# A change to a kernel

A Trainium2 kernel in Tile. Each change is traced through the code before it is run; then its result is given, and at the end why.

## The inputs

From the reference program:

~~~python
D_MODEL = 1024
BATCH = 1
SEQ = 1024
DEPTH = 1
DEC_BATCH = 8
DEC_SEQ = 4
PAST_LEN = 512
PAGE_SIZE = 128
A_HEADS = 8
A_HEAD_DIM = 64
A_WIDTH = A_HEADS * A_HEAD_DIM
Q_BLOCK = 128
B_HEADS = 4
B_HEAD_DIM = 128
B_WIDTH = B_HEADS * B_HEAD_DIM
CONV_W = 4
MLSTM_CHUNK = 64
D_FF = 4 * D_MODEL
N_MOD = 6
RMS_EPS = 1e-6
NEG_INF = -1e30
kernel_name = 'fox_mlstm_hybrid_step'
_drawn_inputs = setup_inputs
def setup_inputs(seed: int = 0) -> dict:
    key = jax.random.key(seed)
    ks = jax.random.split(key, 32)
    f32 = jnp.float32
    n_pages = PAST_LEN // PAGE_SIZE
    n_used = DEC_BATCH * n_pages
    n_phys = n_used + n_used // 4
    n_in = _n_in()
    def nrm(k, shape, s):
        return jax.random.normal(k, shape, f32) * s
    page_table = jax.random.permutation(ks[0], n_phys)[:n_used].reshape(DEC_BATCH, n_pages).astype(jnp.int32)
    return {
        'x_prompt': nrm(ks[1], (BATCH, SEQ, D_MODEL), 1.0),
        'x_sample': nrm(ks[2], (DEC_BATCH, DEC_SEQ, D_MODEL), 1.0),
        'cache_k': nrm(ks[3], (DEPTH, n_phys, PAGE_SIZE, A_HEADS, A_HEAD_DIM), 1.0),
        'cache_v': nrm(ks[4], (DEPTH, n_phys, PAGE_SIZE, A_HEADS, A_HEAD_DIM), 1.0),
        'cache_logf': jax.nn.log_sigmoid(2.0 + nrm(ks[5], (DEPTH, n_phys, PAGE_SIZE, A_HEADS), 1.0)),
        'page_table': page_table,
        'state_C': nrm(ks[6], (DEPTH, DEC_BATCH, B_HEADS, B_HEAD_DIM, B_HEAD_DIM), 0.3),
        'state_n': nrm(ks[7], (DEPTH, DEC_BATCH, B_HEADS, B_HEAD_DIM), 0.3),
        'state_m': nrm(ks[8], (DEPTH, DEC_BATCH, B_HEADS), 1.0),
        'state_conv': nrm(ks[9], (DEPTH, DEC_BATCH, CONV_W - 1, 2 * B_WIDTH), 1.0),
        'c_prompt': nrm(ks[10], (BATCH, D_MODEL), 1.0),
        'c_sample': nrm(ks[11], (DEC_BATCH, D_MODEL), 1.0),
        'w_ada': nrm(ks[12], (DEPTH, D_MODEL, N_MOD * D_MODEL), 0.5 * D_MODEL ** -0.5),
        'b_ada': nrm(ks[13], (DEPTH, N_MOD * D_MODEL), 0.02),
        'g_pre_mix': 1.0 + nrm(ks[14], (DEPTH, D_MODEL), 0.02),
        'g_post_mix': 1.0 + nrm(ks[15], (DEPTH, D_MODEL), 0.02),
        'g_pre_mlp': 1.0 + nrm(ks[16], (DEPTH, D_MODEL), 0.02),
        'g_post_mlp': 1.0 + nrm(ks[17], (DEPTH, D_MODEL), 0.02),
        'w_in': nrm(ks[18], (DEPTH, D_MODEL, n_in), D_MODEL ** -0.5),
        'b_fox_f': 2.0 + nrm(ks[19], (DEPTH, A_HEADS), 0.5),
        'b_ml_i': nrm(ks[20], (DEPTH, B_HEADS), 0.1),
        'b_ml_f': jnp.linspace(3.0, 6.0, B_HEADS, dtype=f32)[None, :] + nrm(ks[21], (DEPTH, B_HEADS), 0.1),
        'conv_w': nrm(ks[22], (DEPTH, CONV_W, 2 * B_WIDTH), CONV_W ** -0.5),
        'conv_b': nrm(ks[23], (DEPTH, 2 * B_WIDTH), 0.02),
        'w_proj_a': nrm(ks[24], (DEPTH, A_WIDTH, D_MODEL), A_WIDTH ** -0.5),
        'w_proj_b': nrm(ks[25], (DEPTH, B_WIDTH, D_MODEL), B_WIDTH ** -0.5),
        'w_out': nrm(ks[26], (DEPTH, D_MODEL, D_MODEL), D_MODEL ** -0.5),
        'w_up': nrm(ks[27], (DEPTH, D_MODEL, D_FF), D_MODEL ** -0.5),
        'w_down': nrm(ks[28], (DEPTH, D_FF, D_MODEL), D_FF ** -0.5),
    }
def setup_inputs(seed=0):
    import zlib
    import numpy as np
    out = dict(_drawn_inputs(seed))
    spreads = {}
    factors = {'cache_logf': 2.725, 'g_post_mix': 22.652, 'g_pre_mlp': 96.44, 'g_post_mlp': 114.016}
    for name, (base, spread) in spreads.items():
        noise = np.random.default_rng([zlib.crc32(name.encode()), seed]).standard_normal(out[name].shape)
        drawn = base * np.exp(spread * noise) if base else spread * noise
        out[name] = __import__('jax').numpy.asarray(drawn.astype(out[name].dtype))
    for name, factor in factors.items():
        out[name] = (out[name] * factor).astype(out[name].dtype)
    return out
~~~

## The kernel

This version passes the check below. Parts that the changes do not touch are left out, as marked.

~~~python
from contextlib import ExitStack, contextmanager, nullcontext
import concourse.bass as bass
import concourse.tile as tile
from concourse import mybir
from concourse.masks import make_identity
from concourse._compat import with_exitstack
F32 = mybir.dt.float32
F32R = mybir.dt.float32r
BF16 = mybir.dt.bfloat16
I32 = mybir.dt.int32
U32 = mybir.dt.uint32
AF = mybir.ActivationFunctionType
ALU = mybir.AluOpType
PSUM = bass.MemoryType.PSUM
DRAM = bass.MemoryType.DRAM
P = 128
D = 1024
NP = 1024
NB = 8
TD = 4
ND = NB * TD
T = NP + ND
CH = ((0, 352), (352, 704), (704, 1056))
TQ = 264
CQ = tuple((a, a + TQ) for a in range(0, T, TQ))
PRE = 4
NPC = 6
NW = 3
TCARGS = {"schedule_with_timeline_sim": True}
X_AT = (0, 1, 1, 1, 0, 0, 0, 6)
GW = 7
EV = ((1, 3),) * 3
CMF = (0,)
RP = (1, 3, 5, 7)
HAT = {5: (0,)}
HO = ((0, 0), (1, 0), (0, 1), (1, 1), (0, 2), (1, 2))
AW = 2
AH, AD = 8, 64
BH, BD = 4, 128
PAST = 512
PAGES = 4
KEYS = PAST + ND
FF = 4096
EPS = 1e-6
NEG = -1e30
KSC = BD ** -0.5
SIG_ORDER = [16, 17, 18, 19] + list(range(16))
G1 = ((0, 1), (1, 2), (2, 3), (3, 4))
ORD = (("u", (0, 1), ((0, 3), (3, 4))), ("d", (0, 1), ()), ("u", (2,), G1), ("d", (2,), ()))
MD = (3, 2)
DH = 2
PRI = {'fd2': 1500, 'fb1': -200, 'fb2': 200, 'fd0': 800, 'fm1': 50, 'mg1': 100, 'fa3': 50, 'mdec': -100, 'mg0': -100, 'md0': 200, 'fd1': -500, 'fa1': 1500, 'ff': 200, 'fdz': 800, 'h00': -200, 'h11': -200, 'h21': 400, 'dx': 50, 'nx': -500}
DH0 = 1
FILL = {'b1': 'sss', 'a0': 'aaa', 'b2': 's', 'a1': '', 'b3': 'ss', 'a2': '', 'a3': 'sssassa', 'dz': 's', 'd0': 's', 'd1': 's', 'd2': '', 'd3': 'a', 'm0': 's', 'm1': 's', 'm2': 'aa', 'm3': 'asaaasaaasaaasaaasaaasaaasaaasaaasaaasaaasaaasaaasaaasaaasaaasaaasaaasaaasaaasaa', 'end': 'sasasasasasasasasasasasasasasasasasasasa'}
def _mark(nc, label):
    pass
@with_exitstack
def hybrid_kernel(ctx: ExitStack, tc: tile.TileContext, ins, outs):
    nc = tc.nc
    pe, act, dve, pool, sp = nc.tensor, nc.scalar, nc.vector, nc.gpsimd, nc.sync
    uid = [0]
    def tl(pl, shape, dt=F32, tag=None, bufs=None):
        uid[0] += 1
        tag = tag or f"u{uid[0]}"
        kw = {} if bufs is None else {"bufs": bufs}
        return pl.tile(list(shape), dt, name=f"{tag}_{uid[0]}", tag=tag, **kw)
    @contextmanager
    def prio(name):
        off = PRI.get(name, 0)
        tc.cur_priority += off
        yield
        tc.cur_priority -= off
    def P_(name, fn, *args):
        with prio(name):
            return fn(*args)
    def f(ap):
        return ap.bitcast(F32)
    def bc(ap, n):
        return ap.broadcast_to(list(ap.shape[:-1]) + [n])
    def tok_tiles(a, b):
        return [(t0, min(t0 + P, b)) for t0 in range(a, b, P)]
    def dram_rows(pr, sm_, t0, t1):
        m = min(max(t0, NP), t1)
        out = [(0, m - t0, pr[t0:m])] if t0 < NP else []
        if t1 > NP:
            out.append((m - t0, t1 - t0, sm_[m - NP:t1 - NP]))
        return out
    x_p = ins["x_prompt"].rearrange("a s d -> (a s) d")
# ... lines 89 to 95 left out
    w_pb = ins["w_proj_b"].rearrange("l k c -> (l k) c")
    w_out = ins["w_out"].rearrange("l k c -> (l k) c")
    w_up = ins["w_up"].rearrange("l k c -> (l k) c")
    w_dn = ins["w_down"].rearrange("l k c -> (l k) c")
# ... lines 100 to 115 left out
    cst = ctx.enter_context(tc.tile_pool(name="cst", bufs=1))
    dr = ctx.enter_context(tc.tile_pool(name="dr", bufs=1, space=DRAM))
    ps = ctx.enter_context(tc.tile_pool(name="ps", bufs=1, space=PSUM))
    work = ExitStack()
    wp = work.enter_context(tc.tile_pool(name="wp", bufs=2))
    fp_ = work.enter_context(tc.tile_pool(name="fp", bufs=1))
    hps = ExitStack()
    hp = hps.enter_context(tc.tile_pool(name="hp", bufs=1, side="right"))
    big = work.enter_context(tc.tile_pool(name="big", bufs=1))
    def slot(role, shape, dt=F32):
        uid[0] += 1
        n, w = {"Pt": (3, KEYS * 2), "PT": (2, T)}.get(role, (1, T))
        t = big.tile([P, w], dt, name=f"{role}_{uid[0]}", tag=role, bufs=n)
# ... lines 129 to 131 left out
        t = t[:shape[0], 0:m]
        if len(shape) == 3:
            t = t.rearrange("p (a b) -> p a b", b=shape[2])
        elif len(shape) == 4:
            t = t.rearrange("p (a b c) -> p a b c", b=shape[2], c=shape[3])
        return t
    PSB = {"g": 3, "s": 2, "t": 2, "o": 1}
    def bank(tag):
        return tl(ps, [P, 512], F32, "ps_" + tag, PSB[tag])
# ... lines 141 to 145 left out
    def load_x(i):
        xt = slot(("QA", "QB", "KA", "KB", "VA", "VB", "vT", "Pt", "Pt")[i], [P, D])
        for r0, r1, src in dram_rows(x_p, x_s, *ttl[i]):
            sp.dma_start(xt[r0:r1], src)
        return xt
    def ada_piece(i):
        return 1 - i // 2 % 2, i // 4, i % 2
    def load_ada(i):
        s_, q, kh = ada_piece(i)
# ... lines 155 to 160 left out
        wr = []
# ... lines 162 to 214 left out
    def split_w(shape, src, fil=False):
        nb = NW
        wr = tl(wp, shape, F32, "wr", nb)
        sp.dma_start(wr, src)
        wh = tl(wp, shape, F32R, "wh", nb)
        wl = tl(wp, shape, F32R, "wl", nb)
        lo_turn[0] += 1
        act.copy(wh, wr)
        (dve if lo_turn[0] % 2 else pool).tensor_sub(wl, wr, f(wh))
        return wh, wl
    def ada_finish(s, k0, n, msb, mod, pt):
        ptv = pt.rearrange("p (a b) -> p a b", b=9)
        for k in range(n):
            pe.matmul(ptv[:, k], msb[:, k * P:(k + 1) * P], sum4, start=True, stop=True)
        dve.tensor_tensor(mod[:, k0:k0 + n], ptv, bc(b_ada_c[:, s * 8 + k0:s * 8 + k0 + n].unsqueeze(2), 9), ALU.add)
# ... lines 230 to 232 left out
    def gain(mod, g, plus):
        dve.scalar_tensor_tensor(mod, mod, plus, bc(g.unsqueeze(2), 9), ALU.add, ALU.mult)
    def ada_first(i):
        s_, q, kh = ada_piece(i)
        wr = ada_w[i]
# ... lines 238 to 250 left out
    def norm_x(i):
        n = ttl[i][1] - ttl[i][0]
        xt = x_l[i]
        sq = slot("stg", [P, D])
        ss = tl(cst, [P, 1], F32, "xss", 3)
        act.activation(sq[:n], xt[:n], AF.Square, accum_out=ss[:n])
        vv = tl(cst, [P, 1], F32, "xvv", 3)
        dve.tensor_scalar(vv[:n], ss[:n], 1.0 / D, EPS, ALU.mult, ALU.add)
        rr = tl(cst, [P, 1], F32, "xrr", 3)
        pool.tensor_tensor(rr[:n], vv[:n], mhalf[:n], ALU.pow)
        dve.tensor_scalar(xt[:n], xt[:n], rr[:n], None, ALU.mult)
        xts.append(xt)
    H = []
# ... lines 264 to 291 left out
    def load_params():
        prow = slot("stg", [120, P])
        act.dma_start(prow[0:48], ins["b_ada"].rearrange("l (r p) -> (l r) p", p=P))
        for i, nm in enumerate(("g_pre_mix", "g_post_mix", "g_pre_mlp", "g_post_mlp")):
            act.dma_start(prow[48 + 8 * i:56 + 8 * i], ins[nm].rearrange("l (r p) -> (l r) p", p=P))
        act.dma_start(prow[80:112], ins["conv_w"].rearrange("l j (r p) -> (l j r) p", p=P))
        act.dma_start(prow[112:120], ins["conv_b"].rearrange("l (r p) -> (l r) p", p=P))
        pt = bank("t")
        pe.transpose(pt[:, :120], prow, ident[:120, :120])
        dve.tensor_copy(prm, pt[:, :120])
# ... lines 302 to 306 left out
        wr = tl(wp, [P, 8, 72], F32, "wr", NW)
# ... lines 308 to 310 left out
        wh = tl(wp, [P, 8, 72], F32R, "wh", NW)
        wl = tl(wp, [P, 8, 72], F32R, "wl", NW)
# ... lines 313 to 322 left out
        for _ in range(X_AT[i]):
# ... lines 324 to 332 left out
    for q, ci in HO:
        while len(xts) < min(9, 3 * ci + 3):
            P_("nx", norm_x, len(xts))
        if (ci, q) not in h_done:
            P_(f"h{ci}{q}", h_part, ci, q)
    def gemm(w, nk, rh, rl, evac, M=P, chunks=CH, bk="g", hook=None):
        wh, wl = w
        for a, b in chunks:
            acc = bank(bk)
            o = acc[:M, :b - a]
            for k in range(nk):
                pe.matmul(o, wh[:, k], rh(k, a, b), start=(k == 0), stop=False)
                pe.matmul(o, wh[:, k], rl(k, a, b), start=False, stop=False)
                last = pe.matmul(o, wl[:, k], rh(k, a, b), start=False, stop=(k == nk - 1))
                if hook:
                    hook(last.ins)
            evac(a, b, o)
    def parts(X):
        return (lambda k, a, b: X[a // 352][0][:, k, :b - a]), (lambda k, a, b: X[a // 352][1][:, k, :b - a])
    h_h, h_l = parts(H)
    def wcol(w, c0, nk=8, k0=0, n=P, fil=False):
        return split_w([P, nk, n], w[k0 * P:(k0 + nk) * P, c0:c0 + n].rearrange("(k p) c -> p k c", p=P), fil)
    def half(w, i):
        return tuple(x[:, :, i * P:(i + 1) * P] for x in w)
    def gemm_h(c0, evac):
        gemm(wcol(w_in, c0), 8, h_h, h_l, evac)
    op = work.enter_context(tc.tile_pool(name="op", bufs=1))
    oT = tl(op, [P, 4, T], F32, "oT", 1)
    dps = ExitStack()
    dp = dps.enter_context(tc.tile_pool(name="dp", bufs=1, side="right"))
# ... lines 363 to 369 left out
    def gather(dst, src, i, b):
        pool.indirect_dma_start(dst, None, src, bass.IndirectOffsetOnAxis(idx[:, i, b:b + 1], 0))
    _mark(nc, "gates")
    d_sg = tl(dr, [20, P, T], F32, "d_sg")
    def sig_unit(i):
        c0 = 3600 + i * P if i < 16 else 3088 + (i - 16) * P
        def evac(a, b, o):
            sg = tl(fp_, [P, 352], F32, "sgo", 2)
            act.activation(sg, o, AF.Sigmoid)
            sp.dma_start(d_sg[i, :, a:b], sg)
        gemm(wcol(w_in, c0, fil=True), 8, h_h, h_l, evac, bk="g")
    def ada_unit(s, q):
        for q2 in range(2):
            ada_quarter(s, q, q2, bank("g"))
    def ada_quarter(s, q, q2, acc):
        c0 = s * D + q * 512 + q2 * 256
        for kh in range(2):
            wr = tl(wp, [P, 4, 256], F32, "wr", NW)
            sp.dma_start(wr, w_ada[kh * 512:(kh + 1) * 512, c0:c0 + 256].rearrange("(k p) c -> p k c", p=P))
            for k in range(4):
                pe.matmul(acc[32 * k:32 * k + 32, 0:256], cs[:, kh * 4 + k], wr[:, k], start=kh == 0, stop=kh == 1)
        msb = tl(fp_, [P, 352], F32, "sgo", 2)[:, 0:256]
        act.copy(msb, acc[:, 0:256])
        ada_finish(s, 4 * q + 2 * q2, 2, msb, mods[s], acc[:, 256:274])
    sigs = [(sig_unit, i) for i in SIG_ORDER]
    adas = [(ada_unit, s_, q_) for s_ in (2, 3, 4, 5) for q_ in (0, 1)]
    def fill(at):
        for c in FILL[at]:
            lst = sigs if c == "s" else adas
            if lst:
                _mark(nc, "fill")
                u = lst.pop(0)
                with prio("f" + at):
                    u[0](*u[1:])
# ... lines 404 to 409 left out
    if True:
        LF = slot("Pt", [72, T])
        gemm(gate_w, 8, h_h, h_l, lambda a, b, o: act.activation(LF[:, a:b], o, AF.Identity, bias=bias), M=72)
        R = 36
        e = slot("Pt", [R, T])
        u = slot("Pt", [R, T])
        L = slot("nF", [R, T])
# ... lines 417 to 428 left out
        on = bc(one[:R, 0:1], NP)
        F = e[:, 0:NP]
# ... lines 431 to 433 left out
        CS = slot("stg", [72, T])
# ... lines 435 to 458 left out
    def dprep():
# ... lines 460 to 474 left out
        A = slot("PT", [P, T])
# ... lines 476 to 480 left out
        B = slot("PT", [P, T])
        LR = B[:64, 0:PAST + TD]
# ... lines 483 to 494 left out
    def qkv(fp):
# ... lines 496 to 500 left out
        QA = slot("QA", [P, NP], F32R)
        QB = slot("QB", [P, NP], F32R)
        def evac_q(a, b, o):
            e_ = min(b, NP)
            n = e_ - a
            act.activation(QA[0:64, a:e_], o[0:64, :n], AF.Copy, scale=0.125)
            act.activation(QB[64:128, a:e_], o[64:128, :n], AF.Copy, scale=0.125)
            dve.scalar_tensor_tensor(QA[64:128, a:e_], o[0:64, :n], 0.125, f(QA[0:64, a:e_]), ALU.mult, ALU.subtract)
            dve.scalar_tensor_tensor(QB[0:64, a:e_], o[64:128, :n], 0.125, f(QB[64:128, a:e_]), ALU.mult, ALU.subtract)
            if b > NP:
                act.activation(qd_h[:, fp], o[:, n:], AF.Copy, scale=0.125)
                dve.scalar_tensor_tensor(qd_l[:, fp], o[:, n:], 0.125, f(qd_h[:, fp]), ALU.mult, ALU.subtract)
# ... lines 513 to 516 left out
        KL = slot("KL", [P, NP], F32R)
        KA = slot("KA", [P, NP], F32R)
        KB = slot("KB", [P, NP], F32R)
# ... lines 520 to 548 left out
        VA = slot("VA", [P, 8, P], F32R)
        VB = slot("VB", [P, 8, P], F32R)
# ... lines 551 to 557 left out
    for fp in range(4):
        heads = nxt
        KL = heads[2]
        _mark(nc, f"attn{fp}")
        if True:
            for hd in range(2):
                Q, K, V = heads[hd]
# ... lines 565 to 625 left out
    if True:
        HK = KEYS // 2
        def dec_scores(g):
            QB = slot("raw", [P, 1024], F32R)
# ... lines 630 to 640 left out
            for b2 in range(2):
# ... lines 642 to 646 left out
                for ft in range(4):
# ... lines 648 to 650 left out
                    KT = slot("Pt", [P, 2, KEYS], F32R)
# ... lines 652 to 665 left out
        def dec_softmax(g, sA, sB, last):
# ... lines 667 to 682 left out
            PD = slot(("stg", "nF")[g % 2], [P, 5, 2, 64], F32R)
# ... lines 684 to 718 left out
        PD = P_("dx", dec_softmax, 0, *sc)
        with tc.issue_after(sc[2]):
            fill("dz")
        for g in range(4):
# ... lines 723 to 727 left out
            if g < 3:
                PD = P_("dx", dec_softmax, g + 1, *sc)
# ... lines 730 to 733 left out
    def merge_1(hook):
        _mark(nc, "merge")
        m1.extend(slot(r, [P, T]) for r in ("QB", "KA", "KB", "nF", "vT", "stg", "Pt", "Pt"))
# ... lines 737 to 742 left out
        def merge_a(ft):
            sp.dma_start(m1[ft], d_sg[ft])
            def evac(a, b, o):
                dve.tensor_tensor(m1[ft][:, a:b], o, m1[ft][:, a:b], ALU.mult)
            return evac
        for ft in range(8):
# ... lines 749 to 754 left out
    ms = mss.enter_context(tc.tile_pool(name="ms", bufs=1, side="right"))
    hb_ = []
    if True:
# ... lines 758 to 764 left out
        def conv(col0, r, role):
            xc = slot("stg", [P, 3 + NP])
            dve.memset(xc[:, 0:3], 0.0)
            def evac(a, b, o):
                e_ = min(b, NP)
                act.copy(xc[:, 3 + a:3 + e_], o[:, :e_ - a])
                if b > NP:
                    act.copy(xd[:, r, :, 3:3 + TD], o[:, e_ - a:].rearrange("p (b t) -> p b t", t=TD))
# ... lines 773 to 780 left out
        def mg(h):
# ... lines 782 to 784 left out
            vT = slot(roles[2], [P, NP])
            def evac(a, b, o):
                e_ = min(b, NP)
                act.copy(vT[:, a:e_], o[:, :e_ - a])
                if b > NP:
                    act.copy(qkd[:, 2, h], o[:, e_ - a:])
# ... lines 791 to 794 left out
        def mrec(h, qT, kT, vT):
# ... lines 796 to 809 left out
            E = slot("Pt", [P, 8, P])
# ... lines 811 to 840 left out
            C = None
            for c in range(8):
# ... lines 843 to 863 left out
                C = Cn
# ... lines 865 to 944 left out
        def mdec_heads():
            pkb, gw, wsb, nT, decay = (mdv[k] for k in ("pkb", "gw", "wsb", "nT", "decay"))
            for h in range(BH):
# ... lines 948 to 954 left out
                pe.transpose(pt[:ND, P:2 * P], kd, ident)
                pe.matmul(pt[:ND, 256:256 + ND], kd, qd, start=True, stop=True)
                act.copy(Vd[:, 0:P], pt[:ND, 0:P])
                kv = tl(mp, [ND, P + ND], F32, "kv", 2)
                act.copy(kv, pt[:ND, P:256 + ND])
                Ed = tl(mp, [ND, ND], F32, "Ed", 2)
                yield
                dve.scalar_tensor_tensor(Ed, pkb[:ND, 0, h], gw[:, 0, h:h + 1], mask_e, ALU.add, ALU.add)
                act.activation(Ed, Ed, AF.Exp)
# ... lines 964 to 968 left out
                po = bank("o")
                pe.matmul(po[:, 0:ND], Vd[:, 0:P], Ed, start=True, stop=False)
                for b in range(NB):
                    if b % 2 == 0:
                        yield
                    pe.matmul(po[:, b * TD:(b + 1) * TD], Cd[:, b], qsd[:, b * TD:(b + 1) * TD], start=False, stop=(b == NB - 1))
                yield
                pe.matmul(po[:, ND:2 * ND], one[:ND], Ed, start=True, stop=False)
                pe.matmul(po[:, ND:2 * ND], one, qn, start=False, stop=True)
                dd = tl(mp, [P, 2, ND], F32, "dd", 2)
                act.copy(dd[:, 0], po[:, 0:ND])
# ... lines 980 to 985 left out
                for b0 in (0, 3, 6):
                    nb = min(3, NB - b0)
                    yield
                    pm = bank("s")
                    pv = pm[:, 0:3 * (P + 1)].rearrange("p (b e) -> p b e", b=3)
                    for b in range(nb):
                        pe.matmul(pv[:, b], Kd[:, b0 + b], Vd, start=True, stop=True)
                    for b in range(nb):
                        dve.scalar_tensor_tensor(Cd[:, b0 + b], Cd[:, b0 + b], decay[:, b0 + b, h:h + 1], pv[:, b, 0:P], ALU.mult, ALU.add)
                    dve.tensor_tensor(nn_t[:, b0:b0 + nb, h:h + 1], nn_t[:, b0:b0 + nb, h:h + 1], pv[:, 0:nb, P:P + 1], ALU.add)
                sp.dma_start(nC_s[:, h].rearrange("b d e -> d b e"), Cd)
        def mdec_end():
            pt = bank("t")
            pe.transpose(pt[:ND, 0:P], nn_t.rearrange("p b h -> p (b h)"), ident)
            nn_r = tl(mp, [ND, 2, BD], F32, "io", 1)
            dve.tensor_copy(nn_r[:, 0], pt[:ND, 0:P])
            sp.dma_start(nn_s, nn_r[:, 0])
        qkv_h = [P_("mg0", mg, 0), P_("mg1", mg, 1)]
        n_st = 0
        for h in range(BH):
            if h == MD[0]:
                dec_steps = mdec()
            for c in mrec(h, *qkv_h[h]):
                if h >= MD[0] and c % MD[1] == 0 and n_st < 4:
                    _mark(nc, "mdec")
                    P_("md0", next, dec_steps)
                    n_st += 1
                    _mark(nc, f"mrec{h}")
            if h < 2:
                qkv_h.append(P_("mg", mg, h + 2))
            fill(f"m{h}")
        def dec_on(ins):
            turn[0] += 1
            if turn[0] % DH == 0 and turn[0] > DH0:
                _mark(nc, "mdec")
                with prio("mdec"), tc.issue_after(ins):
                    next(dec_steps, None)
                _mark(nc, "merge")
        turn = [0]
# ... lines 1025 to 1027 left out
        for _ in dec_steps:
            pass
        mdec_end()
        for h in range(BH):
# ... lines 1032 to 1036 left out
        sp.dma_start(nn_p, np_r[:BH, 0])
    mss.close()
    hps.close()
    ms2 = ExitStack()
    mgp = ms2.enter_context(tc.tile_pool(name="mg", bufs=1, reuse_waits="tile", side="right"))
    yps = ExitStack()
    yp = yps.enter_context(tc.tile_pool(name="yp", bufs=1, side="right"))
    yl = tl(op, [P, 4, T], F32R, "oT", 1)
    yh = []
    for k in range(4):
        yh.append(slot(("PT", "PT", "Pt", "raw")[k], [P, T], F32R))
        act.copy(yh[k], hb_[k])
        dve.tensor_sub(yl[:, k], hb_[k], f(yh[k]))
    MG = [(tl(mgp, [P, 8, TQ], F32R, "X", 8), tl(mgp, [P, 8, TQ], F32R, "X", 8)) for _ in CQ]
    def merge_b(ft):
        sgs = {}
        for a, b in CQ:
            sgs[a] = tl(yp, [P, TQ], F32, "sg", 6)
            sp.dma_start(sgs[a], d_sg[8 + ft, :, a:b])
        def evac(a, b, o):
            sg = sgs[a]
            dve.tensor_tensor(sg, o, sg, ALU.mult)
            pool.tensor_tensor(sg, m1[ft][:, a:b], sg, ALU.add)
            mh, ml = MG[a // TQ]
            act.copy(mh[:, ft], sg)
            dve.tensor_sub(ml[:, ft], sg, f(mh[:, ft]))
        return evac
    for ft in range(8):
        ev = merge_b(ft)
        if ft % 2 == 0:
            w2 = wcol(w_pb, ft * P, 4, n=2 * P)
        gemm(half(w2, ft % 2), 4, lambda k, a, b: yh[k][:, a:b], lambda k, a, b: yl[:, k, a:b], ev, chunks=CQ)
    yps.close()
    work.close()
    gt_m, sh_f, a_f, gt_f = (mods[i] for i in (2, 3, 4, 5))
    gain(gt_m, g_c["post_mix"], 0.0)
    gain(a_f, g_c["pre_mlp"], 1.0)
    gain(gt_f, g_c["post_mlp"], 0.0)
    w2p = ctx.enter_context(tc.tile_pool(name="w2p", bufs=1, reuse_waits="tile"))
    turn = [0]
    def raw_w(w, k0, nk, c0, n):
        wr = tl(w2p, [P, nk, n], F32, "raw", 3)
        sp.dma_start(wr, w[k0 * P:(k0 + nk) * P, c0:c0 + n].rearrange("(k p) c -> p k c", p=P))
        return wr
    def split4(src):
        h_ = tl(w2p, [P, 4, P], F32R, "ph", NPC)
        l_ = tl(w2p, [P, 4, P], F32R, "pl", NPC)
        act.copy(h_, src)
        turn[0] += 1
        (dve if turn[0] % 3 == 0 else pool).tensor_sub(l_, src, f(h_))
        return h_, l_
    _mark(nc, "wout")
    qps = ExitStack()
    qp = qps.enter_context(tc.tile_pool(name="qp", bufs=1, reuse_waits="tile"))
    nps = ExitStack()
    npl = nps.enter_context(tc.tile_pool(name="np", bufs=1, reuse_waits="tile"))
    d_x1 = tl(dr, [P, 8, T], F32, "d_x1")
    d_u = tl(dr, [FF // P, P, T], F32, "d_u")
    def sums(pl, n):
        w_ = (n + P - 1) // P * P
        t = tl(pl, [P, 640], F32, "ssq", 2)
        pool.memset(t[:, n:w_], 0.0)
        return t
    def rstd(ssq, n):
        nt = (n + P - 1) // P
        pm = bank("o")
        rv = tl(cst, [P, 5], F32, "rv", 2)
        rt = tl(cst, [P, 5], F32, "rt", 2)
        for i in range(nt):
            pe.matmul(pm[:, i:i + 1], ssq[:, i * P:(i + 1) * P], one[:, 0:1], start=True, stop=True)
        dve.tensor_scalar(rv[:, :nt], pm[:, 0:nt], 1.0 / D, EPS, ALU.mult, ALU.add)
        pool.tensor_tensor(rt[:, :nt], rv[:, :nt], bc(mhalf, nt), ALU.pow)
        return rt
    def rstd_bc(pl, ssq, n):
        rt = rstd(ssq, n)
        r = tl(pl, [P, n], F32, "r", 2)
        for c0 in range(0, n, 512):
            c1 = min(c0 + 512, n)
            pr = bank("s")
            for t0 in range(c0, c1, P):
                w_ = min(P, n - t0)
                pe.matmul(pr[:, t0 - c0:t0 - c0 + w_], bc(rt[:w_, t0 // P:t0 // P + 1], P), ident[:w_, :w_], start=True, stop=True)
            act.copy(r[:, c0:c1], pr[:, :c1 - c0])
        return r
    def per_seq(dst, src, v, ft, m, n, op):
        v4 = lambda t_: t_[:, m:n].rearrange("p (b t) -> p b t", t=TD)
        dve.tensor_tensor(v4(dst), v4(src), bc(v[:, ft, 1:9].unsqueeze(2), TD), op)
    def scaled(y, r, gg, ft, m, n):
        dve.scalar_tensor_tensor(y[:, :m], y[:, :m], gg[:, ft, 0:1], r[:, :m], ALU.mult, ALU.mult)
        if m < n:
            dve.tensor_tensor(y[:, m:n], y[:, m:n], r[:, m:n], ALU.mult)
            per_seq(y, y, gg, ft, m, n, ALU.mult)
    def mg_h(k, a, b):
        return MG[a // TQ][0][:, k]
    def mg_l(k, a, b):
        return MG[a // TQ][1][:, k]
    TH = T // 2
    Q = []
    hi, lo = {}, {}
    def xs(pl, dt=F32R):
        return tl(pl, [P, 4, TH], dt, "X", 8 if pl is mgp else 7)
    def part(name, x, hpl, lpl):
        hi[name], lo[name] = xs(hpl), xs(lpl)
        act.copy(hi[name], x)
        dve.tensor_sub(lo[name], x, f(hi[name]))
    for th in range(2):
        a, b = th * TH, (th + 1) * TH
        m = min(b, NP) - a
        Q.append([xs(qp, F32) for _ in range(2)])
        Y = lambda ft: Q[th][ft // 4][:, ft % 4]
        ssq = sums(npl, TH)
        for fp in range(4):
            wr = raw_w(w_out, 0, 8, fp * 2 * P, 2 * P)
            for ft in (2 * fp, 2 * fp + 1):
                pieces = [split4(wr[:, 4 * kh:4 * kh + 4, (ft % 2) * P:(ft % 2 + 1) * P]) for kh in range(2)]
                def evac(a_, b_, o):
                    c = slice(a_ - a, b_ - a)
                    act.copy(Y(ft)[:, c], o)
                    if ft == 0:
                        act.activation(ssq[:, c], o, AF.Square)
                    else:
                        sq = tl(npl, [P, TQ], F32, "sq", 2)
                        act.activation(sq, o, AF.Square)
                        pool.tensor_tensor(ssq[:, c], ssq[:, c], sq, ALU.add)
                for a_, b_ in CQ[2 * th:2 * th + 2]:
                    o = bank("g")[:, :TQ]
                    for k in range(8):
                        (wh, wl), kk = pieces[k // 4], k % 4
                        pe.matmul(o, wh[:, kk], mg_h(k, a_, b_), start=(k == 0), stop=False)
                        pe.matmul(o, wh[:, kk], mg_l(k, a_, b_), start=False, stop=False)
                        pe.matmul(o, wl[:, kk], mg_h(k, a_, b_), start=False, stop=(k == 7))
                    evac(a_, b_, o)
        xT = [xs(mgp if th else qp, F32) for _ in range(2)]
        for t0, t1 in tok_tiles(a, b):
            w_ = t1 - t0
            for q in range(2):
                xt = tl(w2p, [P, 512], F32, "S", 4)
                for r0, r1, src in dram_rows(x_p, x_s, t0, t1):
                    sp.dma_start(xt[r0:r1], src[:, q * 512:(q + 1) * 512])
                pt = bank("t").rearrange("p (a b) -> p a b", b=P)
                for k in range(4):
                    pe.transpose(pt[:, k, :w_], xt[:w_, k * P:(k + 1) * P], ident[:w_, :w_])
                act.copy(xT[q][:, :, t0 - a:t1 - a], pt[:, :, :w_])
        r = rstd_bc(npl, ssq, TH)
        ssq2 = sums(npl, TH)
        for ft in range(8):
            y = Y(ft)
            scaled(y, r, gt_m, ft, m, TH)
            (pool if ft % 2 else dve).tensor_tensor(y, y, xT[ft // 4][:, ft % 4], ALU.add)
            if ft == 0:
                act.activation(ssq2[:, :TH], y, AF.Square)
            else:
                sq = tl(npl, [P, TH], F32, "sq2", 2)
                act.activation(sq, y, AF.Square)
                (dve if ft % 2 else pool).tensor_tensor(ssq2[:, :TH], ssq2[:, :TH], sq, ALU.add)
            if ft % 4 == 3:
                sp.dma_start(d_x1[:, ft - 3:ft + 1, a:b], Q[th][ft // 4])
        r2 = rstd_bc(npl, ssq2, TH)
        for ft in range(8):
            y = Y(ft)
            scaled(y, r2, a_f, ft, m, TH)
            act.activation(y[:, :m], y[:, :m], AF.Identity, bias=sh_f[:, ft, 0:1])
            if m < TH:
                per_seq(y, y, sh_f, ft, m, TH, ALU.add)
        if th == 0:
            for kq in range(2):
                part(kq, Q[0][kq], qp, mgp)
    nps.close()
    _mark(nc, "up")
    def operands():
        (B11, B21), (B12, B22) = Q
        t3 = xs(qp, F32)
        pool.tensor_tensor(t3, B22, B12, ALU.subtract)
        dve.tensor_tensor(B12, B12, B11, ALU.subtract)
        dve.tensor_tensor(B11, B22, B12, ALU.subtract)
        dve.tensor_tensor(B21, B21, B11, ALU.subtract)
        part("T2", B11, mgp, mgp)
        part("T1", B12, mgp, mgp)
        part("T4", B21, mgp, mgp)
        part("T3", t3, qp, qp)
        part("B22", B22, qp, qp)
    stg = ExitStack()
    sgp = stg.enter_context(tc.tile_pool(name="sgp", bufs=1, reuse_waits="tile"))
    bank_n = [0]
    def bank8():
        bank_n[0] += 1
        return bank("gggsstto"[bank_n[0] % 8])
    SUB = ((0, TQ), (TQ, TH))
    def product(accs_, w, x, first):
        wh, wl = w
        for (s0, s1), acc in zip(SUB, accs_):
            o = acc[:, :TQ]
            for k in range(4):
                pe.matmul(o, wh[:, k], hi[x][:, k, s0:s1], start=first and k == 0, stop=False, skip_group_check=True)
                pe.matmul(o, wh[:, k], lo[x][:, k, s0:s1], start=False, stop=False, skip_group_check=True)
                pe.matmul(o, wl[:, k], hi[x][:, k, s0:s1], start=False, stop=k == 3, skip_group_check=True)
    def u_out(c, ft, th):
        act.activation(c, c, AF.Relu)
        act.activation(c, c, AF.Square)
        sp.dma_start(d_u[ft, :, th * TH:(th + 1) * TH], c)
    def first_two(i):
        wr = raw_w(w_up, 0, 8, 2 * i * P, P)
        A11, A12 = split4(wr[:, 0:4]), split4(wr[:, 4:8])
        ab, bb = [bank8() for _ in SUB], [bank8() for _ in SUB]
        s = tl(sgp, [P, TH], F32, "s", PRE)
        c11 = tl(sgp, [P, TH], F32, "c", 3)
        product(ab, A11, 0, True)
        for (s0, s1), acc in zip(SUB, ab):
            act.copy(s[:, s0:s1], acc[:, :TQ])
        product(bb, A12, 1, True)
        for (s0, s1), acc in zip(SUB, bb):
            dve.tensor_tensor(c11[:, s0:s1], acc[:, :TQ], s[:, s0:s1], ALU.add)
        u_out(c11, 2 * i, 0)
        return s
    def pair(i, s=None):
        wr = raw_w(w_up, 0, 8, 2 * i * P, 2 * P)
        a11, a12, a21, a22 = wr[:, 0:4, 0:P], wr[:, 4:8, 0:P], wr[:, 0:4, P:], wr[:, 4:8, P:]
        S = [tl(w2p, [P, 4, P], F32, "S", 4) for _ in range(4)]
        dve.tensor_tensor(S[0], a21, a22, ALU.add)
        dve.tensor_tensor(S[1], S[0], a11, ALU.subtract)
        dve.tensor_tensor(S[2], a11, a21, ALU.subtract)
        dve.tensor_tensor(S[3], a12, S[1], ALU.subtract)
        ab = [bank8() for _ in SUB]
        tiles = {}
        def read(what):
            for n_, ((s0, s1), acc) in enumerate(zip(SUB, ab)):
                t = tl(sgp, [P, TQ], F32, "v", 4)
                tiles[what, n_] = t
                if pre:
                    dve.tensor_tensor(t, acc[:, :TQ], s[:, s0:s1], ALU.add)
                else:
                    act.copy(t, acc[:, :TQ])
        def add(c, what, bb):
            for n_, ((s0, s1), acc) in enumerate(zip(SUB, bb)):
                dve.tensor_tensor(c[:, s0:s1], acc[:, :TQ], tiles[what, n_], ALU.add)
        quad = lambda: tl(sgp, [P, TH], F32, "c", 3)
        pre = s is not None
        if not pre:
            product(ab, split4(a11), 0, True)
            read("M1")
            bb = [bank8() for _ in SUB]
            product(bb, split4(a12), 1, True)
            c11 = quad()
            add(c11, "M1", bb)
            u_out(c11, 2 * i, 0)
        product(ab, split4(S[1]), "T2", pre)
        read("U2")
        db = [bank8() for _ in SUB]
        product(db, split4(S[0]), "T1", True)
        product(ab, split4(S[2]), "T3", False)
        read("U3")
        c22 = quad()
        add(c22, "U3", db)
        u_out(c22, 2 * i + 1, 1)
        product(ab, split4(a22), "T4", False)
        c21 = quad()
        for (s0, s1), acc in zip(SUB, ab):
            if pre:
                dve.tensor_tensor(c21[:, s0:s1], acc[:, :TQ], s[:, s0:s1], ALU.add)
            else:
                act.copy(c21[:, s0:s1], acc[:, :TQ])
        u_out(c21, 2 * i + 1, 0)
        product(db, split4(S[3]), "B22", False)
        c12 = quad()
        add(c12, "U2", db)
        u_out(c12, 2 * i, 1)
    kept = [first_two(i) for i in range(PRE)]
    operands()
    for i in range(FF // (2 * P)):
        pair(i, kept[i] if i < PRE else None)
    stg.close()
    qps.close()
    ms2.close()
    _mark(nc, "down")
    FC = 4
    NJ = FF // (FC * P)
    dnp = ctx.enter_context(tc.tile_pool(name="dnp", bufs=1, reuse_waits="tile"))
    xw = ctx.enter_context(tc.tile_pool(name="xw", bufs=1, reuse_waits="tile", side="right"))
    def trio(tag):
        t = [tl(dnp, [P, T], F32, tag, 8).rearrange("p (a b) -> p a b", b=352) for _ in range(3)]
        return lambda ft: t[ft // 3][:, ft % 3]
    def load_u(j):
        out = []
        for i in range(FC):
            lt = tl(dnp, [P, T], F32R, "ul", 8)
            ht = tl(dnp, [P, T], F32R, "uh", 8)
            sp.dma_start(f(lt), d_u[j * FC + i])
            act.copy(ht, f(lt))
            (dve if i % 2 else pool).tensor_sub(lt, f(lt), f(ht))
            out.append((ht, lt))
        return (lambda k, a, b: out[k][0][:, a:b]), (lambda k, a, b: out[k][1][:, a:b])
    acc_t = [tl(xw, [P, 8, 352], F32, f"acc{c}", 1) for c in range(3)]
    accs = [lambda ft, c=c: acc_t[c][:, ft] for c in range(3)]
    wd = []
    for j in range(NJ):
        u_h, u_l = load_u(j)
        def down_evac(ft):
            def evac(a, b, o):
                if j == 0:
                    act.copy(accs[a // 352](ft), o)
                else:
                    dve.tensor_tensor(accs[a // 352](ft), accs[a // 352](ft), o, ALU.add)
            return evac
        for q in range(2):
            wr = raw_w(w_dn, j * FC, FC, q * 512, 512)
            for c in range(4):
                if j < NJ - 1:
                    gemm(split4(wr[:, :, c * P:(c + 1) * P]), FC, u_h, u_l, down_evac(4 * q + c))
                else:
                    d_h = tl(xw, [P, FC, P], F32R, f"dh{4 * q + c}", 1)
                    d_l = tl(xw, [P, FC, P], F32R, f"dl{4 * q + c}", 1)
                    act.copy(d_h, wr[:, :, c * P:(c + 1) * P])
                    dve.tensor_sub(d_l, wr[:, :, c * P:(c + 1) * P], f(d_h))
                    wd.append((d_h, d_l))
    def load_x1(a, b):
        t = [tl(dnp, [P, T], F32, "uh", 8).rearrange("p (a b) -> p a b", b=352) for _ in range(3)]
        for i, n_ in enumerate((3, 3, 2)):
            sp.dma_start(t[i][:, 0:n_], d_x1[:, 3 * i:3 * i + n_, a:b])
        return lambda ft: t[ft // 3][:, ft % 3]
    def residual(a, b):
        x1 = load_x1(a, b)
        yts = []
        for t0, t1 in tok_tiles(a, b):
            yt = tl(dnp, [P, T], F32, "ul", 8)[:, :D]
            for q in range(2):
                pt = bank("s")
                for k in range(4):
                    pe.transpose(pt[:t1 - t0, k * P:(k + 1) * P], x1(q * 4 + k)[:, t0 - a:t1 - a], ident)
                act.copy(yt[:t1 - t0, q * 512:(q + 1) * 512], pt[:t1 - t0])
            yts.append(yt)
        return yts
    def down_last(a, b):
        n = b - a
        m = min(b, NP) - a
        acc = accs[a // 352]
        ssq = sums(xw, n)
        for ft in range(8):
            def evac(a_, b_, o):
                dve.tensor_tensor(acc(ft), acc(ft), o, ALU.add)
                sq = tl(xw, [P, 352], F32, "sq2", 2) if ft else ssq[:, :352]
                act.activation(sq, acc(ft), AF.Square)
                if ft:
                    (dve if ft == 7 else pool).tensor_tensor(ssq[:, :352], ssq[:, :352], sq, ALU.add)
                dve.tensor_scalar(acc(ft)[:, :m], acc(ft)[:, :m], gt_f[:, ft, 0:1], None, ALU.mult)
                if b > NP:
                    per_seq(acc(ft), acc(ft), gt_f, ft, m, n, ALU.mult)
            gemm(wd[ft], FC, u_h, u_l, evac, chunks=((a, b),))
        return ssq
    def finish(a, b, yts, ssq):
        acc = accs[a // 352]
        rt = rstd(ssq, b - a)
        for i, (t0, t1) in enumerate(tok_tiles(a, b)):
            w_ = t1 - t0
            yt = yts[i]
            for q in range(2):
                pt = bank("g" if b == T and i else "t")
                for k in range(4):
                    pe.transpose(pt[:w_, k * P:(k + 1) * P], acc(q * 4 + k)[:, t0 - a:t1 - a], ident)
                yq = yt[:w_, q * 512:(q + 1) * 512]
                dve.scalar_tensor_tensor(yq, pt[:w_], rt[:w_, i:i + 1], yq, ALU.mult, ALU.add)
            for r0, r1, dst in dram_rows(y_p, y_s, t0, t1):
                sp.dma_start(dst, yt[r0:r1])
    def finish_cm(a, b, ssq):
        n = b - a
        acc = accs[a // 352]
        x1 = load_x1(a, b)
        r = rstd_bc(xw, ssq, n)
        for ft in range(8):
            dve.tensor_tensor(acc(ft), acc(ft), r, ALU.mult)
            (pool if ft in RP else dve).tensor_tensor(acc(ft), acc(ft), x1(ft), ALU.add)
        for t0, t1 in tok_tiles(a, b):
            w_ = t1 - t0
            yt = tl(dnp, [P, T], F32, "ul", 8)[:, :D]
# ... lines 1410 to 1414 left out
            for r0, r1, dst in dram_rows(y_p, y_s, t0, t1):
                sp.dma_start(dst, yt[r0:r1])
    yts = None if 0 in CMF else residual(*CH[0])
    for c, (a, b) in enumerate(CH):
        ssq = down_last(a, b)
        y_ = yts
        if c < 2 and c + 1 not in CMF:
            yts = residual(*CH[c + 1])
        if c in CMF:
            P_("ff", finish_cm, a, b, ssq)
        else:
            finish(a, b, y_, ssq)
_INS = [
    "x_prompt", "x_sample", "cache_k", "cache_v", "cache_logf", "page_table", "state_C", "state_n", "state_m",
    "state_conv", "c_prompt", "c_sample", "w_ada", "b_ada", "g_pre_mix", "g_post_mix", "g_pre_mlp", "g_post_mlp",
    "w_in", "b_fox_f", "b_ml_i", "b_ml_f", "conv_w", "conv_b", "w_proj_a", "w_proj_b", "w_out", "w_up", "w_down",
]
_OUTS = [
# ... lines 1433 to 1437 left out
def kernel(**inputs):
# ... lines 1439 to 1442 left out
    arrays, ins = {}, {}
    for name in _INS:
        a = np.ascontiguousarray(inputs[name])
        arrays[f"in_{name}"] = a
        ins[name] = nc.dram_tensor(f"in_{name}", a.shape, mybir.dt.from_np(a.dtype), kind="ExternalInput").ap()
    outs = [nc.dram_tensor(f"out_{i}", s, F32, kind="ExternalOutput").ap() for i, s in enumerate(_OUTS)]
    with tile.TileContext(nc, **TCARGS) as tc:
        hybrid_kernel(tc, ins, outs)
    r = run_bass_kernel_spmd(nc, [arrays], core_ids=[0])
    return tuple(r.results[0][f"out_{i}"] for i in range(len(_OUTS)))
~~~

## The check

Each version is built for the chip and then run in the instruction-level simulator with its race detector on. The run must end, and the outputs must be finite and agree with the reference within bounds. A version can fail by a data race, a semaphore race, a deadlock, NaN or inf, wrong values, a read of memory that it has not written, or a refusal by the build. The simulator fills memory that was never written with NaN and refuses most reads of bytes that still belong to an earlier tile. Tile gives a tile its slot at its first write; tiles of one tag take their slots in the order in which the code first writes them, while other ready work may be reordered; a deadlock over slots is found when the kernel is built.

## Change 1, to the kernel above

~~~diff
--- before.py
+++ after.py
@@ -23,7 +23,11 @@
 CH = ((0, 352), (352, 704), (704, 1056))
 TQ = 264
 CQ = tuple((a, a + TQ) for a in range(0, T, TQ))
-PRE = 4
+PRE = 6
+TH = T // 2
+NORM_AT = ((0, 0), (0, 1), (2, 1), (3, 1), (4, 0), (4, 1))
+XT_AT = (3, 4, 5, 6, 7)
+NORM2_AT = (0, 1, 4, 5, 6, 7)
 NPC = 6
 NW = 3
 TCARGS = {"schedule_with_timeline_sim": True}
@@ -1075,7 +1079,7 @@
     w2p = ctx.enter_context(tc.tile_pool(name="w2p", bufs=1, reuse_waits="tile"))
     turn = [0]
     def raw_w(w, k0, nk, c0, n):
-        wr = tl(w2p, [P, nk, n], F32, "raw", 3)
+        wr = tl(w2p, [P, nk, n], F32, "raw", 2)
         sp.dma_start(wr, w[k0 * P:(k0 + nk) * P, c0:c0 + n].rearrange("(k p) c -> p k c", p=P))
         return wr
     def split4(src):
@@ -1091,6 +1095,7 @@
     nps = ExitStack()
     npl = nps.enter_context(tc.tile_pool(name="np", bufs=1, reuse_waits="tile"))
     d_x1 = tl(dr, [P, 8, T], F32, "d_x1")
+    d_s = tl(dr, [PRE, P, TH], F32, "d_s")
     d_u = tl(dr, [FF // P, P, T], F32, "d_u")
     def sums(pl, n):
         w_ = (n + P - 1) // P * P
@@ -1107,9 +1112,8 @@
         dve.tensor_scalar(rv[:, :nt], pm[:, 0:nt], 1.0 / D, EPS, ALU.mult, ALU.add)
         pool.tensor_tensor(rt[:, :nt], rv[:, :nt], bc(mhalf, nt), ALU.pow)
         return rt
-    def rstd_bc(pl, ssq, n):
-        rt = rstd(ssq, n)
-        r = tl(pl, [P, n], F32, "r", 2)
+    def rstd_bc(pl, rt, n):
+        r = tl(pl, [P, TH], F32, "n", 8 if pl is npl else 1)[:, :n]
         for c0 in range(0, n, 512):
             c1 = min(c0 + 512, n)
             pr = bank("s")
@@ -1130,7 +1134,6 @@
         return MG[a // TQ][0][:, k]
     def mg_l(k, a, b):
         return MG[a // TQ][1][:, k]
-    TH = T // 2
     Q = []
     hi, lo = {}, {}
     def xs(pl, dt=F32R):
@@ -1139,34 +1142,13 @@
         hi[name], lo[name] = xs(hpl), xs(lpl)
         act.copy(hi[name], x)
         dve.tensor_sub(lo[name], x, f(hi[name]))
-    for th in range(2):
+    def after(ins):
+        return tc.issue_after(ins) if ins is not None else nullcontext()
+    Y = lambda th, ft: Q[th][ft // 4][:, ft % 4]
+    ssqs = {}
+    def turn_x(th):
         a, b = th * TH, (th + 1) * TH
-        m = min(b, NP) - a
-        Q.append([xs(qp, F32) for _ in range(2)])
-        Y = lambda ft: Q[th][ft // 4][:, ft % 4]
-        ssq = sums(npl, TH)
-        for fp in range(4):
-            wr = raw_w(w_out, 0, 8, fp * 2 * P, 2 * P)
-            for ft in (2 * fp, 2 * fp + 1):
-                pieces = [split4(wr[:, 4 * kh:4 * kh + 4, (ft % 2) * P:(ft % 2 + 1) * P]) for kh in range(2)]
-                def evac(a_, b_, o):
-                    c = slice(a_ - a, b_ - a)
-                    act.copy(Y(ft)[:, c], o)
-                    if ft == 0:
-                        act.activation(ssq[:, c], o, AF.Square)
-                    else:
-                        sq = tl(npl, [P, TQ], F32, "sq", 2)
-                        act.activation(sq, o, AF.Square)
-                        pool.tensor_tensor(ssq[:, c], ssq[:, c], sq, ALU.add)
-                for a_, b_ in CQ[2 * th:2 * th + 2]:
-                    o = bank("g")[:, :TQ]
-                    for k in range(8):
-                        (wh, wl), kk = pieces[k // 4], k % 4
-                        pe.matmul(o, wh[:, kk], mg_h(k, a_, b_), start=(k == 0), stop=False)
-                        pe.matmul(o, wh[:, kk], mg_l(k, a_, b_), start=False, stop=False)
-                        pe.matmul(o, wl[:, kk], mg_h(k, a_, b_), start=False, stop=(k == 7))
-                    evac(a_, b_, o)
-        xT = [xs(mgp if th else qp, F32) for _ in range(2)]
+        xT = xTs[th]
         for t0, t1 in tok_tiles(a, b):
             w_ = t1 - t0
             for q in range(2):
@@ -1177,31 +1159,79 @@
                 for k in range(4):
                     pe.transpose(pt[:, k, :w_], xt[:w_, k * P:(k + 1) * P], ident[:w_, :w_])
                 act.copy(xT[q][:, :, t0 - a:t1 - a], pt[:, :, :w_])
-        r = rstd_bc(npl, ssq, TH)
+            yield
+    def norms(th):
+        a, b = th * TH, (th + 1) * TH
+        m = min(b, NP) - a
+        xT = xTs[th]
+        rt = rstd(ssqs[th], TH)
+        yield
+        r = rstd_bc(npl, rt, TH)
         ssq2 = sums(npl, TH)
         for ft in range(8):
-            y = Y(ft)
+            y = Y(th, ft)
             scaled(y, r, gt_m, ft, m, TH)
             (pool if ft % 2 else dve).tensor_tensor(y, y, xT[ft // 4][:, ft % 4], ALU.add)
             if ft == 0:
                 act.activation(ssq2[:, :TH], y, AF.Square)
             else:
-                sq = tl(npl, [P, TH], F32, "sq2", 2)
+                sq = tl(npl, [P, TH], F32, "n", 8)
                 act.activation(sq, y, AF.Square)
                 (dve if ft % 2 else pool).tensor_tensor(ssq2[:, :TH], ssq2[:, :TH], sq, ALU.add)
             if ft % 4 == 3:
                 sp.dma_start(d_x1[:, ft - 3:ft + 1, a:b], Q[th][ft // 4])
-        r2 = rstd_bc(npl, ssq2, TH)
+        yield
+        rt = rstd(ssq2, TH)
+        yield
+        r2 = rstd_bc(npl, rt, TH)
         for ft in range(8):
-            y = Y(ft)
+            y = Y(th, ft)
             scaled(y, r2, a_f, ft, m, TH)
             act.activation(y[:, :m], y[:, :m], AF.Identity, bias=sh_f[:, ft, 0:1])
             if m < TH:
                 per_seq(y, y, sh_f, ft, m, TH, ALU.add)
-        if th == 0:
-            for kq in range(2):
-                part(kq, Q[0][kq], qp, mgp)
-    nps.close()
+            if th == 0 and ft % 4 == 3:
+                part(ft // 4, Q[0][ft // 4], qp, mgp)
+        yield
+    xTs, turns = {}, {}
+    chain = iter(())
+    for th in range(2):
+        a = th * TH
+        Q.append([xs(qp, F32) for _ in range(2)])
+        ssq = ssqs[th] = sums(npl, TH)
+        for fp in range(4):
+            wr = raw_w(w_out, 0, 8, fp * 2 * P, 2 * P)
+            for ft in (2 * fp, 2 * fp + 1):
+                pieces = [split4(wr[:, 4 * kh:4 * kh + 4, (ft % 2) * P:(ft % 2 + 1) * P]) for kh in range(2)]
+                for si, (a_, b_) in enumerate(CQ[2 * th:2 * th + 2]):
+                    o = bank("g")[:, :TQ]
+                    for k in range(8):
+                        (wh, wl), kk = pieces[k // 4], k % 4
+                        pe.matmul(o, wh[:, kk], mg_h(k, a_, b_), start=(k == 0), stop=False)
+                        pe.matmul(o, wh[:, kk], mg_l(k, a_, b_), start=False, stop=False)
+                        last = pe.matmul(o, wl[:, kk], mg_h(k, a_, b_), start=False, stop=(k == 7))
+                    c = slice(a_ - a, b_ - a)
+                    y = Y(th, ft)[:, c]
+                    dve.tensor_copy(y, o)
+                    if ft == 0:
+                        act.activation(ssq[:, c], y, AF.Square)
+                    else:
+                        sq = tl(npl, [P, TQ], F32, "v", 4)
+                        act.activation(sq, y, AF.Square)
+                        pool.tensor_tensor(ssq[:, c], ssq[:, c], sq, ALU.add)
+                    with after(last.ins):
+                        if (ft, si) in NORM_AT:
+                            next(chain, None)
+                        if si and ft in XT_AT:
+                            if th not in turns:
+                                xTs[th] = [xs(mgp if th else qp, F32) for _ in range(2)]
+                                turns[th] = turn_x(th)
+                            next(turns[th], None)
+        for _ in chain:
+            pass
+        for _ in turns[th]:
+            pass
+        chain = norms(th)
     _mark(nc, "up")
     def operands():
         (B11, B21), (B12, B22) = Q
@@ -1215,12 +1245,10 @@
         part("T4", B21, mgp, mgp)
         part("T3", t3, qp, qp)
         part("B22", B22, qp, qp)
-    stg = ExitStack()
-    sgp = stg.enter_context(tc.tile_pool(name="sgp", bufs=1, reuse_waits="tile"))
     bank_n = [0]
-    def bank8():
+    def bank8(which="gggsstto"):
         bank_n[0] += 1
-        return bank("gggsstto"[bank_n[0] % 8])
+        return bank(which[bank_n[0] % len(which)])
     SUB = ((0, TQ), (TQ, TH))
     def product(accs_, w, x, first):
         wh, wl = w
@@ -1229,26 +1257,29 @@
             for k in range(4):
                 pe.matmul(o, wh[:, k], hi[x][:, k, s0:s1], start=first and k == 0, stop=False, skip_group_check=True)
                 pe.matmul(o, wh[:, k], lo[x][:, k, s0:s1], start=False, stop=False, skip_group_check=True)
-                pe.matmul(o, wl[:, k], hi[x][:, k, s0:s1], start=False, stop=k == 3, skip_group_check=True)
+                last = pe.matmul(o, wl[:, k], hi[x][:, k, s0:s1], start=False, stop=k == 3, skip_group_check=True)
+        return last.ins
     def u_out(c, ft, th):
         act.activation(c, c, AF.Relu)
         act.activation(c, c, AF.Square)
         sp.dma_start(d_u[ft, :, th * TH:(th + 1) * TH], c)
-    def first_two(i):
+    def first_two(i, n_):
         wr = raw_w(w_up, 0, 8, 2 * i * P, P)
         A11, A12 = split4(wr[:, 0:4]), split4(wr[:, 4:8])
-        ab, bb = [bank8() for _ in SUB], [bank8() for _ in SUB]
-        s = tl(sgp, [P, TH], F32, "s", PRE)
-        c11 = tl(sgp, [P, TH], F32, "c", 3)
-        product(ab, A11, 0, True)
+        ab, bb = [bank8("gggtt") for _ in SUB], [bank8("gggtt") for _ in SUB]
+        s = tl(npl, [P, TH], F32, "n", 8)
+        c11 = tl(npl, [P, TH], F32, "n", 8)
+        last = product(ab, A11, 0, True)
+        step(last, 2 * n_)
         for (s0, s1), acc in zip(SUB, ab):
             act.copy(s[:, s0:s1], acc[:, :TQ])
-        product(bb, A12, 1, True)
+        last = product(bb, A12, 1, True)
+        step(last, 2 * n_ + 1)
         for (s0, s1), acc in zip(SUB, bb):
             dve.tensor_tensor(c11[:, s0:s1], acc[:, :TQ], s[:, s0:s1], ALU.add)
         u_out(c11, 2 * i, 0)
-        return s
-    def pair(i, s=None):
+        sp.dma_start(d_s[n_], s)
+    def pair(i, pre):
         wr = raw_w(w_up, 0, 8, 2 * i * P, 2 * P)
         a11, a12, a21, a22 = wr[:, 0:4, 0:P], wr[:, 4:8, 0:P], wr[:, 0:4, P:], wr[:, 4:8, P:]
         S = [tl(w2p, [P, 4, P], F32, "S", 4) for _ in range(4)]
@@ -1258,9 +1289,12 @@
         dve.tensor_tensor(S[3], a12, S[1], ALU.subtract)
         ab = [bank8() for _ in SUB]
         tiles = {}
+        if pre:
+            s = tl(npl, [P, TH], F32, "n", 8)
+            sp.dma_start(s, d_s[i])
         def read(what):
             for n_, ((s0, s1), acc) in enumerate(zip(SUB, ab)):
-                t = tl(sgp, [P, TQ], F32, "v", 4)
+                t = tl(npl, [P, TQ], F32, "v", 4)
                 tiles[what, n_] = t
                 if pre:
                     dve.tensor_tensor(t, acc[:, :TQ], s[:, s0:s1], ALU.add)
@@ -1269,8 +1303,7 @@
         def add(c, what, bb):
             for n_, ((s0, s1), acc) in enumerate(zip(SUB, bb)):
                 dve.tensor_tensor(c[:, s0:s1], acc[:, :TQ], tiles[what, n_], ALU.add)
-        quad = lambda: tl(sgp, [P, TH], F32, "c", 3)
-        pre = s is not None
+        quad = lambda: tl(npl, [P, TH], F32, "n", 8)
         if not pre:
             product(ab, split4(a11), 0, True)
             read("M1")
@@ -1300,11 +1333,18 @@
         c12 = quad()
         add(c12, "U2", db)
         u_out(c12, 2 * i, 1)
-    kept = [first_two(i) for i in range(PRE)]
+    def step(last, at):
+        if at in NORM2_AT:
+            with after(last):
+                next(chain, None)
+    for i in range(PRE):
+        first_two(i, i)
+    for _ in chain:
+        pass
     operands()
     for i in range(FF // (2 * P)):
-        pair(i, kept[i] if i < PRE else None)
-    stg.close()
+        pair(i, i < PRE)
+    nps.close()
     qps.close()
     ms2.close()
     _mark(nc, "down")
@@ -1400,7 +1440,7 @@
         n = b - a
         acc = accs[a // 352]
         x1 = load_x1(a, b)
-        r = rstd_bc(xw, ssq, n)
+        r = rstd_bc(xw, rstd(ssq, n), n)
         for ft in range(8):
             dve.tensor_tensor(acc(ft), acc(ft), r, ALU.mult)
             (pool if ft in RP else dve).tensor_tensor(acc(ft), acc(ft), x1(ft), ALU.add)
~~~

### Trace

1. Hunks in order.
- Constants: PRE 4 to 6, TH global (528), schedules NORM_AT, XT_AT, NORM2_AT.
- raw_w: tag "raw" in w2p 3 to 2 slots.
- d_s: new DRAM tile [6, 128, 528].
- rstd_bc: takes rt; r becomes tag "n", 8 slots in npl, 1 in xw.
- wout loop: split into turn_x and norms generators; the evacuation goes by dve.tensor_copy, Square reads y; sq uses tag "v" (4); part moves inside the last ft loop; npl stays open.
- sgp removed; bank8 takes a string; product returns its last matmul.
- first_two: banks "gggtt", s and c11 tag "n", s stored to d_s.
- pair: s reloaded from d_s; tags "v" and "n" in npl.
- Driver: step() advances norms(1) inside first_two; finish_cm calls rstd itself.

2. SBUF while w2p, qp, npl and mgp are open, bytes per partition. Before: npl held ssq 2×2560, r 2×2112, sq 2×1056, sq2 2×2112 = 15680; sgp later held s 4×2112, c 3×2112, v 4×1056 = 19008. raw was 3×8192. After: npl holds 5120 + 8×2112 + 4×1056 = 26240, and raw is 16384. The old peak was 24576 + 19008 = 43584, the new one 16384 + 26240 = 42624. The peak shrinks by 960 bytes. In xw, r grows from 2×1408 to 1×2112, also less. Space fits.

3. Two raw slots. In the wout loop each wr is read only by split4 for its two ft. In pair(i), wr is read up to split4(a22); pair i+1 takes the other slot, and pair i+2 waits on pair i, which does not depend on it. first_two and the down loop read wr only in splits. No cycle.

4. Schedule of th=0. chain is empty. XT_AT with si=1 gives five calls at ft 3..7; tok_tiles(0,528) has five tiles with one yield each (after the q loop), and the drain ends the generator. xTs[0] takes qp "X": Q[0] 2 slots plus xT0 2 = 4 of 7.

5. Schedule of th=1, where chain = norms(0) with yields after rstd, after the first loop, after the second rstd, after the last loop. Calls: (0,0) rstd(ssqs[0]); (0,1) r and first loop; (2,1) second rstd; (3,1) r2, last loop and part(0), part(1); (4,0) ends the generator.

6. qp "X" during th=1. Q[1][0] is first written at ft 0: 5 live. At (0,1) the last read of xT0 is issued (`xT[ft // 4][:, ft % 4]`); xT0[0] frees after ft 3, xT0[1] after ft 7 of that loop, which need only r and Q[0]. hi[0], hi[1] come at (3,1), Q[1][1] at ft 4. Live at the end: Q0 2, Q1 2, hi 2 = 6, and t3 in operands makes 7, as in the old code. No overflow.

7. mgp "X", 8 slots, all MG. MG[0], MG[1] (4 tiles) are read only for CQ[0:2], so they free after th=0's matmuls. At th=1, (3,1), lo[0] and lo[1] are written, then xTs[1] (2 tiles) in the same block. That is 4 new tiles for 4 freed slots. MG[2:4] free after th=1. operands then needs T2, T1, T4 (6 tiles): lo0, lo1 live, xT1 freed in norms(1), so 2 + 6 = 8. It fits exactly.

8. Tag "ssq", 2 slots. Write order: ssqs[0] (memset at the start of th=0), ssqs[1] (start of th=1), ssq2 of norms(0) at (0,1), ssq2 of norms(1). ssq2(0) needs ssqs[0] released; its last reader is rstd at (0,0), issued earlier. ssq2(1) needs one of ssqs[1] or ssq2(0); ssq2(0) is done at (2,1). Each tile is covered: columns 0:528 by Square at ft 0 (both si halves in the main loop), 528:640 by `pool.memset(t[:, n:w_], 0.0)`. rstd reads 5×128 = 640 columns, all written.

9. Is ssqs[th] complete before rstd? norms(th) is created after the th loop; its first next happens at th=1 (0,0) or in first_two(0). All eight ft additions precede it in trace order. The `ssq` name in the main loop is rebound per th and not captured by a generator.

10. rt now lives across a yield. Tag "rt" has 2 slots; each rt is read by the rstd_bc in the next segment, before the following rstd. Only one chain is active at a time. Bank "o" (1 slot) is written and read inside rstd; first_two's "gggtt" avoids "o" and "s", so rstd and rstd_bc never wait on an open product bank.

11. Banks in first_two: four consecutive picks from the cycle g,g,g,t,t hold at most 3 g or 2 t, within PSB. Each step(last, ...) runs between a product and its reads; these steps add only "o" and "s" use. turn_x(1) has been drained, so "t" is free. Leftover banks of the previous call are released by its own reads. In pair, bank_n starts at 24 after six calls against 16 before; both are 0 mod 8. Pre pairs take 4 banks, others 6, so the phase shifts for i≥4, but any six consecutive picks of "gggsstto" stay within 3, 2, 2, 1. ab, bb, db within one pair are at most six picks.

12. norms(1) in first_two: at=0 rstd; at=1 r and the first loop; at=4 (i=2) rstd; at=5 last loop; at=6 ends. Tag "n" at at=1: s(0) written before, r, sq ×7 each released after its add, then c11. Live count stays near 3 plus in-flight stores; 8 slots suffice. s and c11 are created early but get slots at first write. first_two reads only hi/lo of 0 and 1, written at step 5; operands overwrites Q0, not hi/lo. operands follows the drain, so Q[1] is final.

13. issue_after edges. They tie only PE instructions of the block behind `last`, which precedes them in trace order. Do those matmuls block later ones? rstd_bc matmuls need rt from pool and a free "s" bank, neither waiting on later PE work. The edges point backward only.

14. d_s. first_two(i, i) writes d_s[i] for i 0..5 after both act.copy halves cover s[:, 0:528]; pair(i, True) reads d_s[i] for i<6. It is a DRAM pool tile like d_u, so Tile orders the load behind the store's completion; the Trainium skill, "DMA: Bandwidth & Descriptors", states that queue order alone would not. With pre, ab starts with `start=pre` and s = A11·B11 is added at each read, the same arithmetic as before. "n" live in pair: s plus up to three quads.

15. Tag "v": U2 (2) and U3 (2) live together, 4 slots, as before; M1 frees before U2. Earlier sq tiles are released long before.

16. New operands: dve.tensor_copy fp32 PSUM to SBUF is legal; Square on y reads what that copy wrote. finish_cm: r[:, :352] of a 528-wide tile, one call since CMF=(0,); its left-out lines are not judged.

17. No fault found. The tightest places are the exact slot counts of steps 6 and 7 and the write order of "ssq", each closed by an earlier-issued last reader. The riskiest new access is the reload `sp.dma_start(s, d_s[i])`, closed by `sp.dma_start(d_s[n_], s)` on a tracked tile. The forecast is a pass, with a slot deadlock or a space refusal the residual risk.

Verdict before the run: it passes the check (chance of passing: 77 in 100).

### Result

The version passed the check. It also gave the right result on a Trainium2 chip.

## Why change 1 passed

A near version deadlocked:

~~~text
DeadlockException: Deadlock detected!
Tile ps_s_2154_11867 (needed by I-11868, InstMatmult from kernel.py::1122) is waiting for a slot of tag 'ps_s' of pool 'ps' (bufs=2); all of that tag's slots are held by ps_s_2146_11802, ps_s_2147_11803.
Tile raw_2263_12567 (needed by I-12568, InstDMACopy from kernel.py::1083) is waiting for a slot of tag 'raw' of pool 'w2p' (bufs=2); all of that tag's slots are held by raw_2214_12288, raw_2236_12385.
Tile ps_t_2197_12154 (needed by I-12160, InstMatmult from kernel.py::1258) is waiting for a slot of tag 'ps_t' of pool 'ps' (bufs=2); all of that tag's slots are held by ps_t_2169_11950, ps_t_2170_11951.
[cut]
~~~

From that version to this one:

~~~diff
--- before.py
+++ after.py
@@ -1247,7 +1247,7 @@
         part("B22", B22, qp, qp)
     bank_n = [0]
-    def bank8():
+    def bank8(which="gggsstto"):
         bank_n[0] += 1
-        return bank("gggsstto"[bank_n[0] % 8])
+        return bank(which[bank_n[0] % len(which)])
     SUB = ((0, TQ), (TQ, TH))
     def product(accs_, w, x, first):
@@ -1267,5 +1267,5 @@
         wr = raw_w(w_up, 0, 8, 2 * i * P, P)
         A11, A12 = split4(wr[:, 0:4]), split4(wr[:, 4:8])
-        ab, bb = [bank8() for _ in SUB], [bank8() for _ in SUB]
+        ab, bb = [bank8("gggtt") for _ in SUB], [bank8("gggtt") for _ in SUB]
         s = tl(npl, [P, TH], F32, "n", 8)
         c11 = tl(npl, [P, TH], F32, "n", 8)
~~~

The weak place is `step(last, 2 * n_ + 1)`. It traces a segment of norms(1) between `product(bb, A12, 1, True)` and the `dve.tensor_tensor(c11[:, s0:s1], ...)` that frees bb. `bank8("gggtt")` keeps "s" and "o" out of first_two, so `bank("s")` in rstd_bc never waits on a product's bank.

The deciding rule is the check's: tiles of one tag are first written in code order. Slot counts come from `PSB`.

In the near version first_two(0) picks indices 1 to 4 of "gggsstto": ab gets g, g and bb gets s, s, both "ps_s" slots. rstd_bc then needs a third slot before it can write r. r and c11 share tag "n" with r written first, so c11 waits on r, and bb is freed only by c11's write.

The message fits: ps_s_2154 waits on ps_s_2146 and ps_s_2147. It is the seventh tile after them in code order (s, c11, pm, rv, rt, r, pr). The printed part of the message names no tag "n" link, so that link is likely, not shown. ps_t_2169 and ps_t_2170 are likely ab of first_two(1); that wait and the raw wait likely follow from the stall.

The kernel before the change also gave bb both "s" banks, but no norm segment stood between product and read.

The trace in hindsight. Step 10 decided it: "gggtt" avoids "o" and "s". Steps 11 and 13 repeat the point for the segments inside first_two. The trace did not spell out the cycle through tag "n", and step 17, though it kept a slot deadlock as a residual risk, put the tightest places in the slots of steps 6 and 7 and the order of "ssq", not in the PSUM banks.

Step 2 recounts correctly (43584 against 42624, 960 less) but compares only the changed pools. Step 6 closed operands on the old code. Step 12's live count was an estimate, and step 14 relied on Tile tracking d_s. Step 16 left finish_cm's unprinted lines unjudged. The build and the pass settle the space and slot doubts; the chip run gave right values.

To carry over. When a generator segment is traced between a matmul group and the reads that free its PSUM banks, list the bank tags the segment takes and check that the open group cannot hold all their slots. Check also whether those reads write a tile whose tag the segment writes first.
